# A change to a kernel

A Trainium2 kernel in raw Bass. Each change is traced through the code before it is run; then its result is given, and at the end why.

## The inputs

From the reference program:

~~~python
D_MODEL = 2048
BATCH = 1
SEQ = 256
DEPTH = 1
N_MEM = 256
MEM_HEADS = 4
MEM_HD = 256
BRANCH_WIDTH = 1024
MEM_WIDTH = MEM_HEADS * MEM_HD
HG_HEADS = 8
HG_DK = 128
HG_DV = 128
HG_WIDTH = HG_HEADS * HG_DK
HG_CHUNK = 64
MLA_HEADS = 8
MLA_Q_RANK = 512
MLA_KV_RANK = 512
MLA_NOPE = 128
MLA_ROPE = 64
MLA_V = 128
MLA_QK = MLA_NOPE + MLA_ROPE
MLA_WIDTH = MLA_HEADS * MLA_V
ROPE_THETA = 10000.0
Q_BLOCK = 128
N_BRANCH = 3
D_FF = -(-8 * D_MODEL // (3 * 256)) * 256
ALPHA = (2.0 * DEPTH) ** 0.25
BETA = (8.0 * DEPTH) ** -0.25
LN_EPS = 1e-5
RMS_EPS = 1e-6
IN_SPLITS = (HG_WIDTH, HG_WIDTH, HG_WIDTH, HG_WIDTH, HG_WIDTH,
             MLA_Q_RANK, MLA_KV_RANK, MLA_ROPE, MEM_WIDTH, N_BRANCH * D_MODEL)
IN_WIDTH = sum(IN_SPLITS)
kernel_name = "hybrid_hgrn2_mla_memory_deepnorm_encoder"
_drawn_inputs = setup_inputs
def setup_inputs(seed: int = 0) -> dict:
    key = jax.random.key(seed)
    ks = jax.random.split(key, 24)
    f32 = jnp.float32
    L = DEPTH
    def nrm(k, shape, scale):
        return jax.random.normal(k, shape, f32) * scale
    def gain(k, shape):
        return 1.0 + 0.02 * jax.random.normal(k, shape, f32)
    return {
        "x": nrm(ks[0], (BATCH, SEQ, D_MODEL), 1.0),
        "mem": nrm(ks[1], (BATCH, N_MEM, D_MODEL), 1.0),
        "positions": jnp.tile(jnp.arange(SEQ, dtype=jnp.int32)[None, :], (BATCH, 1)),
        "ln_emb_g": gain(ks[2], (D_MODEL,)),
        "ln_emb_b": nrm(ks[3], (D_MODEL,), 0.02),
        "hgrn_lb_logits": nrm(ks[4], (2, DEPTH + 1, HG_WIDTH), 0.5),
        "w_in": nrm(ks[5], (L, D_MODEL, IN_WIDTH), D_MODEL ** -0.5),
        "hgrn_norm_g": gain(ks[6], (L, HG_DV)),
        "mla_g_cq": gain(ks[7], (L, MLA_Q_RANK)),
        "mla_g_ckv": gain(ks[8], (L, MLA_KV_RANK)),
        "mla_w_uq": nrm(ks[9], (L, MLA_Q_RANK, MLA_HEADS * MLA_QK), MLA_Q_RANK ** -0.5),
        "mla_w_ukv": nrm(ks[10], (L, MLA_KV_RANK, MLA_HEADS * (MLA_NOPE + MLA_V)), MLA_KV_RANK ** -0.5),
        "mem_w_kv": nrm(ks[11], (L, D_MODEL, 2 * MEM_WIDTH), D_MODEL ** -0.5),
        "w_branch": nrm(ks[12], (L, N_BRANCH, BRANCH_WIDTH, D_MODEL), BETA * BRANCH_WIDTH ** -0.5),
        "w_o": nrm(ks[13], (L, D_MODEL, D_MODEL), BETA * D_MODEL ** -0.5),
        "ln1_g": gain(ks[14], (L, D_MODEL)),
        "ln1_b": nrm(ks[15], (L, D_MODEL), 0.02),
        "w_ffn_gate": nrm(ks[16], (L, D_MODEL, D_FF), D_MODEL ** -0.5),
        "w_ffn_up": nrm(ks[17], (L, D_MODEL, D_FF), D_MODEL ** -0.5),
        "w_ffn_down": nrm(ks[18], (L, D_FF, D_MODEL), BETA * D_FF ** -0.5),
        "ln2_g": gain(ks[19], (L, D_MODEL)),
        "ln2_b": nrm(ks[20], (L, D_MODEL), 0.02),
    }
def setup_inputs(seed=0):
    import zlib
    import numpy as np
    out = dict(_drawn_inputs(seed))
    spreads = {}
    factors = {'mem': 3.369,
     'ln_emb_b': 2.709,
     'hgrn_lb_logits': 8.0,
     'hgrn_norm_g': 177.424,
     'mla_g_cq': 8.0,
     'mla_g_ckv': 8.0,
     'mla_w_uq': 3.732,
     'mla_w_ukv': 3.011,
     'mem_w_kv': 3.171,
     'ln1_g': 2.673,
     'ln2_g': 24.731,
     'ln2_b': 24.382,
     'ln1_b': 6.073}
    for name, (base, spread) in spreads.items():
        noise = np.random.default_rng([zlib.crc32(name.encode()), seed]).standard_normal(out[name].shape)
        drawn = base * np.exp(spread * noise) if base else spread * noise
        out[name] = __import__('jax').numpy.asarray(drawn.astype(out[name].dtype))
    for name, factor in factors.items():
        out[name] = (out[name] * factor).astype(out[name].dtype)
    return out
~~~

## The kernel

This version passes the check below. Parts that the changes do not touch are left out, as marked.

~~~python
from contextlib import ExitStack
import numpy as np
import concourse.bass as bass
from concourse import mybir
F32 = mybir.dt.float32
F32R = mybir.dt.float32r
I32 = mybir.dt.int32
ALU = mybir.AluOpType
ACT = mybir.ActivationFunctionType
AX_X = mybir.AxisListType.X
P = 128
D = 2048
T = 256
TT = T // P
KD = D // P
BW = 1024
NB = BW // P
RANK = 512
KR = RANK // P
HEADS = 8
NOPE, ROPE, VD = 128, 64, 128
HALF = ROPE // 2
MEM_HEADS, MEM_HD = 4, 256
DFF = 5632
KF = DFF // P
PIECE = 2048
ALPHA = 2.0 ** 0.25
LN_EPS, RMS_EPS = 1e-5, 1e-6
# ... lines 29 to 31 left out
LEVELS = 8
# ... lines 33 to 40 stand in the diff
for _name, _count in PHASES:
    FIRST[_name] = PIECES
# ... lines 43 to 46 left out
GROUP = {}
_g = 0
for _name, _count in PHASES:
# ... lines 50 to 60 stand in the diff
        self.c, self.i, self.step = c, i, step
    def __add__(self, k):
        return Nth(self.c + k, self.i, self.step)
    def at(self, m):
        assert self.step % m == 0
        return self.c % m
    def over(self, m):
        assert self.step % m == 0
        return self.c // m if self.i is None else self.i * (self.step // m) + self.c // m
    def value(self):
        return self.over(1)
def hg_count(pair, step):
    return 11 * pair + (step if step < 10 else 10)
def encoder_program(nc, stream, mem_t, x, pos, ln_rows, lb_logits, hg_gain, c_gains, inv_freq, identity, level_masks,
# ... lines 75 to 78 left out
    base = -(-nc.sbuf_base // 128) * 128
# ... lines 80 to 87 stand in the diff
    ident = at("ident", 96, [P])
# ... lines 89 to 94 left out
    f_fw = at("f_fw", 104, [HEADS, T])
    f_bw = at("f_bw", 112, [HEADS, T])
    q_hg = at("q_hg", 120, [HEADS, T])
# ... lines 98 to 111 left out
    g_hg = at("g_hg", 128, [HEADS, T])
    q_mem = at("q_mem", 120, [NB, T])
# ... lines 114 to 118 left out
    c_raw = at("c_raw", 180, [2 * KR, T])
    k_rope = at("k_rope", 180, [4, 2, T])
# ... lines 121 to 124 left out
    ym_lo = at("ym_lo", 204, [NB, T], F32R)
# ... lines 126 to 132 stand in the diff
    mem_raw = at("mem_raw", 164, [KD, T])
    mem_hi = at("mem_hi", 180, [KD, T], F32R)
    mem_lo = at("mem_lo", 196, [KD, T], F32R)
    h_tok = at("h_tok", 104, [TT, D])
    ln0_rows = at("ln0_rows", 120, [2, D])
    gate = at("gate", 176, [2, 3, 512])
# ... lines 139 to 146 left out
    def cols(a, b):
        return small[:, a:b]
# ... lines 149 to 152 left out
    hgain = cols(80, 81)
    invf = cols(81, 82)
    cgain = cols(84, 84 + 2 * KR)
    head_rows = cols(92, 96)
    mv = small[:, 96:100].rearrange("p (t k) -> p t k", t=2)
# ... lines 158 to 163 stand in the diff
        side = [ctx.enter_context(nc.psum_tensor(f"side{i}", [P, 512], F32)) for i in range(4)]
        def sem(name):
            return ctx.enter_context(nc.semaphore(name))
        raw_full = [sem(f"raw_full{i}") for i in range(4)]
        h_ready = sem("h_ready")
        l_ready = sem("l_ready")
        piece_used = sem("piece_used")
        pair_free = [sem(f"pair_free{i}") for i in range(2)]
        act_step = sem("act_step")
# ... lines 173 to 179 stand in the diff
        ones_set = sem("ones_set")
        mem_h = sem("mem_h")
        mem_l = sem("mem_l")
# ... lines 183 to 195 left out
        c_squared = sem("c_squared")
        c_summed = sem("c_summed")
        c_var = sem("c_var")
        c_root = sem("c_root")
        c_scaled = sem("c_scaled")
        c_hi_done = sem("c_hi_done")
        c_lo_done = sem("c_lo_done")
        q_rotated = sem("q_rotated")
        k_rotated = sem("k_rotated")
        kz_done = sem("kz_done")
# ... lines 206 to 212 left out
        hg_gated = sem("hg_gated")
# ... lines 214 to 219 stand in the diff
        exped = sem("exped")
# ... lines 221 to 226 left out
        gate_full = [sem(f"gate_full{i}") for i in range(2)]
        merged_sum = sem("merged_sum")
        merged_h = sem("merged_h")
        merged_l = sem("merged_l")
# ... lines 231 to 234 left out
        ff_l = sem("ff_l")
# ... lines 236 to 241 left out
        def wait_taken(eng, g):
            g = g if isinstance(g, Nth) else Nth(g)
            eng.wait_ge(pair_free[g.at(2)], (Nth(g.over(2)) if g.i is None else Nth(g.c // 2, g.i, g.step // 2)).value() + 1)
        def hg_at(n, later):
            k = n - later - HG_SLOT
            return divmod(k, HG_STEPS) if 0 <= k < HG_STEPS * PAIRS else None
        @block.sync
# ... lines 249 to 255 stand in the diff
                rounds = (b - a) // 4
                if rounds > 1:
                    with sp.Fori(0, rounds) as i:
                        for j in range(4):
                            load(Nth(a + j, i, 4))
# ... lines 261 to 271 stand in the diff
                sp.dma_start(ln0_rows[:, r, :], ln_rows[r:r + 1, :].to_broadcast([P, D])).then_inc(rows_in, 16)
            load(Nth(2))
            sp.dma_start(ident[:], identity).then_inc(const_in, 16)
            sp.dma_start(masks[:], level_masks).then_inc(const_in, 16)
            sp.dma_start(small[:, 0:32], lb_logits).then_inc(const_in, 16)
# ... lines 277 to 284 left out
            for t in range(TT):
                sp.dma_start(h_scratch[t * P:(t + 1) * P, :], h_tok[:, t, :]).then_inc(h_saved, 16)
            loads(20, HG_END + 1)
            sp.wait_ge(hg_mult, hg_count(PAIRS - 1, 9) + 1)
            for w in range(4):
# ... lines 290 to 296 stand in the diff
            sp.dma_start(k_mem[:].rearrange("p (u b) t -> p u (b t)", b=2),
                         scratch[U_KM:U_KM + 4].rearrange("u p c -> p u c")).then_inc(mem_back, 16)
# ... lines 299 to 305 stand in the diff
                        load(Nth(first + 3 * cg + b, i, 12))
                        if b == 1:
                            if cg == 0:
                                sp.wait_ge(valued, UNITS_ATTN)
                                for w in range(4):
                                    sp.wait_ge(spilled[w], 16 * (UNITS // 4))
                            wait_taken(sp, Nth(GROUP["branch"] + 3 * (cg - 2) + 2, i, 12))
                            sp.dma_start(gate[:, cg % 2, :, :],
                                         scratch[bass.ds(i * 12 + (U_GATES + 3 * cg), 3)]
                                         .rearrange("u p c -> p u c")).then_inc(gate_full[cg % 2], 16)
            first = FIRST["w_o"]
# ... lines 317 to 327 left out
            for t in range(TT):
                sp.wait_ge(out_rows, t + 1)
                sp.dma_start(out[t * P:(t + 1) * P, :], z[:, t, :]).then_inc(out_done, 16)
            sp.wait_ge(out_done, 16 * TT)
        @block.gpsimd
        def _(pool):
            pool.memset(ones[:], 1.0).then_inc(ones_set, 1)
# ... lines 335 to 341 stand in the diff
                if s == 11:
                    pool.wait_ge(hg_taken, hg_count(p, 9) + 1)
                    o = q_hg[:, 2 * p:2 * p + 2, :]
                    pool.tensor_tensor(dst, o, o, ALU.mult).then_inc(hg_packed_k, 1)
# ... lines 346 to 353 left out
                for hand, src in ((0, pre_c), (1, pre_d)):
                    last = pool.tensor_copy(
# ... lines 356 to 373 stand in the diff
        @block.scalar
        def _(act):
            steps = [0]
            def chain(ins):
                steps[0] += 1
                ins.then_inc(act_step, 1)
# ... lines 380 to 391 stand in the diff
                    if w >= 4:
                        act.wait_ge(spilled[w % 4], 16 * (w // 4))
                    if token_major:
                        src = pair[g % 2][:, j, :]
                        dst = spill[:, w % 4, :]
# ... lines 397 to 403 stand in the diff
                    else:
                        chain(ins)
                    act.dma_start(scratch[w], spill[:, w % 4, :]).then_inc(spilled[w % 4], 16)
# ... lines 407 to 422 stand in the diff
                if n == 3:
# ... lines 424 to 429 left out
                if LN_SLOT < n <= LN_SLOT + 8:
                    b = n - 1 - LN_SLOT
                    act.wait_ge(turned, b + 1)
# ... lines 433 to 446 stand in the diff
                    if 2 <= j <= 8 and j % 2 == 0:
                        if name == "f_fw" and j == 2:
# ... lines 449 to 452 left out
                if j in (4, 8):
                    c = j // 4 - 1
                    take(n, GROUP["i_hg"] + c, v_hg[:, :, c * 512:(c + 1) * 512], ACT.Copy, 512)
                j = n - FIRST["c_q"]
# ... lines 457 to 466 stand in the diff
                for name, dst in (("uq_nope", q_nope), ("uk", k_nope)):
                    j = n - FIRST[name]
                    if 1 <= j <= 2:
                        for b in range(2):
# ... lines 471 to 477 stand in the diff
                if 1 <= j <= 2:
                    take(n, GROUP["uv"] + j - 1, v_mla[:, :, (j - 1) * 512:j * 512], ACT.Copy, 512)
# ... lines 480 to 490 stand in the diff
                    k = hg_count(p, s)
# ... lines 492 to 503 left out
                now = hg_at(n, 3)
# ... lines 505 to 511 stand in the diff
            def attention(n):
# ... lines 513 to 531 left out
                if u is not None:
# ... lines 533 to 535 left out
                    else:
                        b = 2 * (u - HEADS)
                        act.activation(yc_hi[:, b:b + 2, :], side[3][:].rearrange("p (k t) -> p k t", k=2), ACT.Copy)\
                           .then_inc(y_h, 1)
# ... lines 540 to 551 stand in the diff
                                           merged[:, cg % 2, :].rearrange("p (b t) -> p b t", b=2), ACT.Copy)\
                               .then_inc(merged_h, 1)
# ... lines 554 to 560 stand in the diff
            norm_root(2)
            for b in range(8):
                act.wait_ge(turned, 8 + b + 1)
                t, k = b // 4, 4 * (b % 4)
# ... lines 565 to 573 stand in the diff
                        wait_taken(act, Nth(g - 1, i, 2))
                        act.activation(silu[:].rearrange("p (b t) -> p b t", b=2), pair[g % 2][:, :, 0:T], ACT.Silu)\
                           .then_inc(pair_free[g % 2], 1)
                    if j == 3:
                        wait_taken(act, Nth(g + 1, i, 2))
# ... lines 579 to 585 stand in the diff
        def _(dve):
            steps = [0]
            def chain(ins):
                steps[0] += 1
                ins.then_inc(dve_step, 1)
# ... lines 591 to 607 stand in the diff
                chain(last)
                chain(dve.bn_aggr(mv[:, t, :], stats[:, t, :, :].rearrange("p c k -> p (c k)")))
            def want_root():
                dve.tensor_scalar(rstd, mv[:, :, 1], LN_EPS, None, ALU.add).then_inc(var_ready, 1)
# ... lines 612 to 658 left out
            def hg_make(p, s):
# ... lines 660 to 693 left out
                if s < 8:
                    at_ = 2 * T - 4 * T // (2 * w)
                    for tot, f in ((tot_fw, f_fw), (tot_bw, f_bw)):
                        pairs = totals(tot, f)
                        flat = tot[:].rearrange("p h t -> p (h t)")
# ... lines 699 to 705 stand in the diff
# ... lines 706 to 729 left out
            def attention(n):
# ... lines 731 to 746 left out
                if u is not None:
# ... lines 748 to 751 left out
                    else:
                        b = 2 * (u - HEADS)
                        dve.tensor_tensor(yc_lo[:, b:b + 2, :], side[3][:].rearrange("p (k t) -> p k t", k=2),
                                          yc_hi[:, b:b + 2, :].bitcast(F32), ALU.subtract).then_inc(y_l, 1)
            def slot(n):
                if n == 1:
                    for t in range(TT):
# ... lines 759 to 765 stand in the diff
# ... lines 766 to 772 left out
                for d, (name, f) in enumerate((("f_fw", f_fw), ("f_bw", f_bw))):
                    j = n - FIRST[name]
                    if 2 <= j <= 8 and j % 2 == 0:
                        wait_taken(dve, GROUP[name] + j // 2 - 1)
                        for h in (j - 2, j - 1):
                            last = dve.tensor_scalar(f[:, h, :], f[:, h, :], lb_rest[:, d, h:h + 1], lb[:, d, h:h + 1],
# ... lines 779 to 794 stand in the diff
                        dve.wait_ge(c_hi_done, j + 1)
                        dve.tensor_tensor(c_lo[:, s, :], c_raw[:, s, :], c_hi[:, s, :].bitcast(F32), ALU.subtract)\
                           .then_inc(c_lo_done, 1)
# ... lines 798 to 818 left out
# ... lines 819 to 846 stand in the diff
                        free = pair_free[group.at(2)]
                        if b == 0:
                            dve.tensor_tensor(acc, src, by, ALU.mult).then_inc(free, 1)
                            wait_taken(dve, group)
                        else:
# ... lines 852 to 857 left out
                            else:
                                dve.tensor_tensor(acc, acc, prod, ALU.add).then_inc(merged_sum, 1)
                                dve.wait_ge(merged_h, i * 4 + (cg + 1))
                                dst = bass.ds(i * 8 + 2 * cg, 2)
# ... lines 862 to 873 left out
            def want_root_of_sums(last):
                chain(last)
                for t in range(TT):
                    ins = dve.bn_aggr(mv[:, t, :], stats[:, t, :, :].rearrange("p c k -> p (c k)"))
                chain(ins)
# ... lines 879 to 885 stand in the diff
# ... lines 886 to 891 left out
            n = FIRST["ffn"]
# ... lines 893 to 899 stand in the diff
                        dve.tensor_tensor(ff[:].rearrange("p (b t) -> p b t", b=2), pair[(g0 + 1) % 2][:, :, 0:T],
                                          silu[:].rearrange("p (b t) -> p b t", b=2), ALU.mult).then_inc(pair_free[(g0 + 1) % 2], 1)
                        dve.wait_ge(ff_h, i + 1)
                        dst = bass.ds(i * 2, 2)
                        dve.tensor_tensor(ff_lo[:, dst, :], ff[:].rearrange("p (b t) -> p b t", b=2),
                                          ff_hi[:, dst, :].bitcast(F32), ALU.subtract).then_inc(ff_l, 1)
# ... lines 906 to 913 stand in the diff
# ... lines 914 to 918 left out
        def _(pe):
            def begin(n):
                pe.wait_ge(l_ready, n.value() + 1)
            def begin_group(g):
                g = g if isinstance(g, Nth) else Nth(g)
# ... lines 924 to 931 stand in the diff
                    pe.matmul(out, w_hi[:, k, f], hi[:, a, :], start=first and k == 0, stop=False)
                    pe.matmul(out, w_hi[:, k, f], lo[:, a, :], start=False, stop=False)
# ... lines 934 to 941 stand in the diff
# ... lines 942 to 947 left out
            def f_piece(n, g, half, hi, lo, halves=2):
                begin(n)
                if half == 0:
                    begin_group(g)
                for b in range(2):
                    mm = features(n, pair[g.at(2)][:, b, 0:T], 256, b * P, 8, 8 * half, hi, lo, half == 0,
                                  half == halves - 1)
                mm.then_inc(piece_used, 1)
# ... lines 956 to 966 left out
            def turn(b, src, k0, rows):
# ... lines 968 to 971 left out
                for j in range(4):
# ... lines 973 to 979 stand in the diff
# ... lines 980 to 1050 left out
            def after(n):
# ... lines 1052 to 1058 stand in the diff
                        for b in range(KR):
                            mm = pe.matmul(side[2][:, 0:T], ones[:], c_sq[:, b, :], start=b == 0, stop=b == KR - 1)
                        mm.then_inc(c_summed, 1)
                now = hg_at(n, 1)
                if now:
                    hg_multiply(*now)
                attention(n)
# ... lines 1066 to 1090 stand in the diff
                    n = FIRST[name] + j
# ... lines 1092 to 1099 left out
            for r in range(2):
                n = Nth(FIRST["k_rope"] + r)
                begin(n)
# ... lines 1103 to 1108 stand in the diff
            with pe.Fori(0, 2) as i:
# ... lines 1110 to 1116 stand in the diff
            pe.wait_ge(turned_l, 16)
# ... lines 1118 to 1124 stand in the diff
    w_mem, w_branch, w_o = inputs["mem_w_kv"][0], inputs["w_branch"][0], inputs["w_o"][0]
    w_gate, w_up, w_down = inputs["w_ffn_gate"][0], inputs["w_ffn_up"][0], inputs["w_ffn_down"][0]
    at, begin = 0, {}
    for name, width in (("q", BW), ("i", BW), ("f_fw", BW), ("f_bw", BW), ("g", BW), ("c_q", RANK), ("c_kv", RANK),
                        ("k_rope", ROPE), ("q_mem", BW), ("gates", 3 * D)):
        begin[name] = at
# ... lines 1131 to 1135 left out
    def features(w, c0, width):
        for c in range(c0, c0 + width, 256):
            for half in range(2):
                yield cut(w, 8 * half, 8, slice(c, c + 256))
    def tokens(w, c0, width, quarters=4):
# ... lines 1141 to 1146 left out
    rope = uq + NOPE + np.arange(HALF)
# ... lines 1148 to 1158 stand in the diff
    for part in (0, NOPE):
        for four in range(2):
# ... lines 1161 to 1166 stand in the diff
    for c in range(0, D, 256):
# ... lines 1168 to 1210 left out
~~~

## The check

Each version is built for the chip and then run in the instruction-level simulator with its race detector on. The run must end, and the outputs must be finite and agree with the reference within bounds. A version can fail by a data race, a semaphore race, a deadlock, NaN or inf, wrong values, a read of memory that it has not written, or a refusal by the build. The simulator fills memory that was never written with NaN and refuses most reads of bytes that still belong to an earlier tile.

## Change 1, to the kernel above

~~~diff
--- before.py
+++ after.py
@@ -33,8 +33,8 @@
 PI_A, PI_B = 6.28125, 0.0019350051879882812
 PI_C = 2 * np.pi - PI_A - PI_B
 ROUND = 12582912.0
-PHASES = [("mem_k", 8), ("mem_v", 8), ("q_mem", 8), ("g_hg", 8), ("f_fw", 8), ("f_bw", 8), ("q_hg", 8), ("i_hg", 8),
-          ("c_q", 4), ("c_kv", 4), ("uq_nope", 2), ("uq_rope", 1), ("uk", 2), ("uv", 2), ("k_rope", 2),
+PHASES = [("mem_k", 8), ("mem_v", 8), ("c_q", 4), ("c_kv", 4), ("f_fw", 8), ("f_bw", 8), ("q_hg", 8), ("i_hg", 8),
+          ("uq_nope", 2), ("uq_rope", 1), ("uk", 2), ("uv", 2), ("k_rope", 2), ("q_mem", 8), ("g_hg", 8),
           ("gates", 48), ("branch", 24), ("w_o", 16), ("ffn", 88), ("down", 44)]
 FIRST = {}
 PIECES = 0
@@ -50,11 +50,13 @@
     GROUP[_name] = _g
     _g += GROUPS[_name]
 U_KM, U_VM, U_QM, U_G, U_GATES = 0, 4, 8, 12, 16
+LOOK = 2
 UNITS = U_GATES + 24
 LN_SLOT = 5
-HG_SLOT, HG_STEPS, PAIRS = 57, 12, 4
+HG_SLOT, HG_STEPS, PAIRS = FIRST["i_hg"] + 1, 13, 4
 HG_END = HG_SLOT + HG_STEPS * PAIRS + 3
-ATTN_SLOTS = [84 + 3 * u for u in range(HEADS)] + [114 + 3 * u for u in range(MEM_HEADS)]
+ATTN_SLOTS = [FIRST["q_mem"] + 4 + 4 * u for u in range(HEADS)] + [HG_END + 10 + 3 * u for u in range(MEM_HEADS)]
+assert ATTN_SLOTS[-1] + 4 < FIRST["branch"]
 UNITS_ATTN = len(ATTN_SLOTS)
 class Nth:
     def __init__(self, c, i=None, step=0):
@@ -80,8 +82,8 @@
     def at(name, kb, shape, dt=F32):
         return nc.alloc_sbuf_tensor_at(name, [P] + shape, dt, offset=base + int(kb * KB))
     raw = at("raw", 0, [4, PIECE])
-    weight_hi = at("weight_hi", 32, [2, PIECE], F32R)
-    weight_lo = at("weight_lo", 48, [2, PIECE], F32R)
+    weight_lo = at("weight_lo", 0, [4, PIECE], F32R)
+    weight_hi = at("weight_hi", 32, [4, PIECE], F32R)
     act_hi = at("act_hi", 64, [KD, T], F32R)
     act_lo = at("act_lo", 80, [KD, T], F32R)
     ln2_rows = at("ln2_rows", 64, [2, D])
@@ -126,7 +128,8 @@
     yc_hi = at("yc_hi", 160, [NB, T], F32R)
     yc_lo = at("yc_lo", 168, [NB, T], F32R)
     spill = at("spill", 212, [4, 512])
-    c_sq = at("c_sq", 212, [KR, T])
+    c_sq = at("c_sq", 136, [KR, T])
+    c_rs = at("c_rs", 140, [T])
     rope_x = at("rope_x", 212, [2, 2, T])
     rope_t = at("rope_t", 216, [2, 2, T])
     prob = at("prob", 220, [2, T])
@@ -158,6 +161,7 @@
     rstd = cols(100, 102)
     row_max = cols(104, 106)
     row_sum = cols(106, 108)
+    spare = cols(108, 109)
     stats = small[:, 128:176].rearrange("p (t c k) -> p t c k", t=2, c=4)
     with ExitStack() as ctx:
         pair = [ctx.enter_context(nc.psum_tensor(f"pair{i}", [P, 2, 512], F32)) for i in range(2)]
@@ -173,7 +177,7 @@
         dve_step = sem("dve_step")
         pool_step = sem("pool_step")
         spilled = [sem(f"spilled{i}") for i in range(4)]
-        mem_in = [sem(f"mem_in{i}") for i in range(2)]
+        mem_in = [sem(f"mem_in{i}") for i in range(8)]
         x_in = [sem(f"x_in{i}") for i in range(2)]
         rows_in = sem("rows_in")
         const_in = sem("const_in")
@@ -214,6 +218,8 @@
         yh_h = sem("yh_h")
         yh_l = sem("yh_l")
         g_back = sem("g_back")
+        g_open = sem("g_open")
+        gates_open = sem("gates_open")
         mem_back = sem("mem_back")
         scored = sem("scored")
         maxed = sem("maxed")
@@ -249,7 +255,7 @@
         def _(sp):
             def load(n):
                 if n.c >= 4:
-                    sp.wait_ge(l_ready, (n + -3).value())
+                    sp.wait_ge(piece_used, (n + -3).value())
                 src = stream[n.c] if n.i is None else stream[bass.ds(n.value(), 1)].rearrange("o p c -> p (o c)")
                 sp.dma_start(raw[:, n.at(4), :], src).then_inc(raw_full[n.at(4)], 16)
             def loads(a, b):
@@ -261,11 +267,13 @@
                     a += 4 * rounds
                 for n in range(a, b):
                     load(Nth(n))
-            half = KD // 2
-            sp.dma_start(mem_raw[:, 0:half, :], mem_t[:, 0:half, :]).then_inc(mem_in[0], 16)
-            load(Nth(0))
-            sp.dma_start(mem_raw[:, half:KD, :], mem_t[:, half:KD, :]).then_inc(mem_in[1], 16)
-            load(Nth(1))
+            for c in range(8):
+                two = slice(2 * c, 2 * c + 2)
+                sp.dma_start(mem_raw[:, two, :], mem_t[:, two, :]).then_inc(mem_in[c], 16)
+                if c == 0:
+                    load(Nth(0))
+                if c == 3:
+                    load(Nth(1))
             for t in range(TT):
                 sp.dma_start(h_tok[:, t, :], x[t * P:(t + 1) * P, :]).then_inc(x_in[t], 16)
             for r in range(2):
@@ -290,7 +298,7 @@
                 sp.wait_ge(spilled[w], 16 * (U_G // 4 + 1))
             sp.dma_start(g_hg[:].rearrange("p (u b) t -> p u (b t)", b=2),
                          scratch[U_G:U_G + 4].rearrange("u p c -> p u c")).then_inc(g_back, 16)
-            loads(HG_END + 1, HG_END + 7)
+            loads(HG_END + 1, HG_END + 8)
             sp.wait_ge(yh_l, 1)
             sp.dma_start(q_mem[:].rearrange("p (u b) t -> p u (b t)", b=2),
                          scratch[U_QM:U_QM + 4].rearrange("u p c -> p u c")).then_inc(mem_back, 16)
@@ -299,7 +307,7 @@
             sp.dma_start(v_mem[:].rearrange("p j t c -> p (j t) c"),
                          scratch[U_VM:U_VM + 4].rearrange("u p c -> p u c")).then_inc(mem_back, 16)
             first = FIRST["branch"]
-            loads(HG_END + 7, first)
+            loads(HG_END + 8, first)
             with sp.Fori(0, 2) as i:
                 for cg in range(4):
                     for b in range(3):
@@ -335,7 +343,7 @@
             def hg_pack_k(p, s):
                 k = hg_count(p, s)
                 dst = k_hat[:, k % 2]
-                if s == 10:
+                if s in (10, 12):
                     return
                 if k >= 2:
                     pool.wait_ge(hg_mult, k - 1)
@@ -356,18 +364,14 @@
                         dst.rearrange("p h (b e c) -> p (h b) e c", e=2, c=w)[:, :, hand, :],
                         src[:].rearrange("p h (b e c) -> p (h b) e c", e=2, c=w)[:, :, hand, :])
                 last.then_inc(hg_packed_k, 1)
+            for j in range(2):
+                for g in range(2):
+                    wait_taken(pool, GROUP["c_q"] + 2 * j + g)
+                if j:
+                    pool.wait_ge(c_summed, j)
+                c = c_raw[:, KR * j:KR * (j + 1), :]
+                pool.tensor_tensor(c_sq[:], c, c, ALU.mult).then_inc(c_squared, 1)
             for n in range(HG_SLOT, HG_END + 1):
-                if n == 68 or n == 72:
-                    j = (n - 68) // 4
-                    for g in range(2):
-                        wait_taken(pool, GROUP["c_q"] + 2 * j + g)
-                    if j == 0:
-                        for w in range(4):
-                            pool.wait_ge(spilled[w], 16 * (U_GATES // 4))
-                    else:
-                        pool.wait_ge(c_summed, j)
-                    c = c_raw[:, KR * j:KR * (j + 1), :]
-                    pool.tensor_tensor(c_sq[:], c, c, ALU.mult).then_inc(c_squared, 1)
                 now = hg_at(n, 0)
                 if now:
                     hg_pack_k(*now)
@@ -380,12 +384,10 @@
                 act.wait_ge(act_step, steps[0])
             def split_hi(n):
                 act.wait_ge(raw_full[n.at(4)], (Nth(n.c // 4, n.i, n.step // 4).value() + 1) * 16)
-                if n.c >= 2:
-                    act.wait_ge(piece_used, (n + -1).value())
-                act.activation(weight_hi[:, n.at(2), :], raw[:, n.at(4), :], ACT.Copy).then_inc(h_ready, 1)
+                act.activation(weight_hi[:, n.at(4), :], raw[:, n.at(4), :], ACT.Copy).then_inc(h_ready, 1)
             def ended(n):
                 act.wait_ge(piece_used, n.value() if isinstance(n, Nth) else n)
-            def spill_group(n, g, unit, func, token_major=False):
+            def spill_group(n, g, unit, token_major=False):
                 ended(n)
                 for j in range(2 if token_major else 1):
                     w = unit + j
@@ -397,7 +399,7 @@
                     else:
                         src = pair[g % 2][:, :, 0:T]
                         dst = spill[:, w % 4, :].rearrange("p (b t) -> p b t", b=2)
-                    ins = act.activation(dst, src, func)
+                    ins = act.activation(dst, src, ACT.Copy)
                     if j == (1 if token_major else 0):
                         ins.then_inc(pair_free[g % 2], 1)
                         wait_taken(act, g)
@@ -407,16 +409,16 @@
             def take(n, g, dst, func, columns=T):
                 ended(n)
                 act.activation(dst, pair[g % 2][:, :, 0:columns], func).then_inc(pair_free[g % 2], 1)
-            half = KD // 2
-            for c in range(2):
+            for c in range(8):
+                two = slice(2 * c, 2 * c + 2)
                 act.wait_ge(mem_in[c], 16)
-                act.activation(mem_hi[:, c * half:(c + 1) * half, :], mem_raw[:, c * half:(c + 1) * half, :], ACT.Copy)\
-                   .then_inc(mem_h, 1)
+                act.activation(mem_hi[:, two, :], mem_raw[:, two, :], ACT.Copy).then_inc(mem_h, 1)
                 if c == 0:
                     split_hi(Nth(0))
             split_hi(Nth(1))
+            split_hi(Nth(2))
             def slot(n):
-                split_hi(Nth(n + 1))
+                split_hi(Nth(n + LOOK))
                 if n == 1:
                     act.wait_ge(var_ready, 1)
                     act.activation(rstd, rstd, ACT.Sqrt).then_inc(root_ready, 1)
@@ -433,14 +435,16 @@
                     t, k = b // 4, 4 * (b % 4)
                     act.activation(act_hi[:, k:k + 4, t * P:(t + 1) * P],
                                    side[b % 4][:].rearrange("p (k t) -> p k t", k=4), ACT.Copy).then_inc(turned_h, 1)
-                for name, unit, func in (("mem_k", U_KM, ACT.Copy), ("q_mem", U_QM, ACT.Copy),
-                                         ("g_hg", U_G, ACT.Sigmoid)):
+                for name, unit, count in (("mem_k", U_KM, 8), ("q_mem", U_QM, 8), ("g_hg", U_G, 8),
+                                          ("gates", U_GATES, 48)):
                     j = n - FIRST[name]
-                    if 2 <= j <= 8 and j % 2 == 0:
-                        spill_group(n, GROUP[name] + j // 2 - 1, unit + j // 2 - 1, func)
+                    if 2 <= j <= count and j % 2 == 0:
+                        if name == "q_mem" and j == 2:
+                            act.wait_ge(kz_done, 1)
+                        spill_group(n, GROUP[name] + j // 2 - 1, unit + j // 2 - 1)
                 j = n - FIRST["mem_v"]
                 if j in (4, 8):
-                    spill_group(n, GROUP["mem_v"] + j // 4 - 1, U_VM + 2 * (j // 4 - 1), ACT.Copy, True)
+                    spill_group(n, GROUP["mem_v"] + j // 4 - 1, U_VM + 2 * (j // 4 - 1), True)
                 for name, dst, func in (("f_fw", f_fw, ACT.Sigmoid), ("f_bw", f_bw, ACT.Sigmoid),
                                         ("q_hg", q_hg, ACT.Silu)):
                     j = n - FIRST[name]
@@ -457,10 +461,10 @@
                 if 2 <= j <= 8 and j % 2 == 0:
                     take(n, GROUP["c_q"] + j // 2 - 1, c_raw[:, j - 2:j, :], ACT.Copy)
                 for j in range(2):
-                    if n == 69 + 4 * j:
+                    if n == FIRST["c_q"] + 5 + 4 * j:
                         act.wait_ge(c_var, j + 1)
-                        act.activation(rope_t[:, 1, 0, :], rope_t[:, 1, 0, :], ACT.Sqrt).then_inc(c_root, 1)
-                    if n == 70 + 4 * j:
+                        act.activation(c_rs[:], c_rs[:], ACT.Sqrt).then_inc(c_root, 1)
+                    if n == FIRST["c_q"] + 6 + 4 * j:
                         act.wait_ge(c_scaled, j + 1)
                         act.activation(c_hi[:, KR * j:KR * (j + 1), :], c_raw[:, KR * j:KR * (j + 1), :], ACT.Copy)\
                            .then_inc(c_hi_done, 1)
@@ -471,7 +475,8 @@
                             take(n, GROUP[name] + 2 * (j - 1) + b, dst[:, 4 * (j - 1) + 2 * b:4 * (j - 1) + 2 * b + 2, :],
                                  ACT.Copy)
                 if n == FIRST["uq_rope"] + 1:
-                    act.wait_ge(c_lo_done, 1)
+                    for w in range(4):
+                        act.wait_ge(spilled[w], 16 * 2)
                     for b in range(2):
                         take(n, GROUP["uq_rope"] + b, rope_x[:, b, :, :], ACT.Copy)
                 j = n - FIRST["uv"]
@@ -480,11 +485,6 @@
                 if n == FIRST["k_rope"] + 2:
                     act.wait_ge(q_rotated, 1)
                     take(n, GROUP["k_rope"], rope_x[:, 0, :, :], ACT.Copy)
-                j = n - FIRST["gates"]
-                if 2 <= j <= 48 and j % 2 == 0:
-                    if j == 2:
-                        act.wait_ge(kz_done, 1)
-                    spill_group(n, GROUP["gates"] + j // 2 - 1, U_GATES + j // 2 - 1, ACT.Sigmoid)
                 now = hg_at(n, 0)
                 if now and now[1] <= 8:
                     p, s = now
@@ -505,7 +505,10 @@
                 if now and now[1] == 11:
                     act.wait_ge(hg_taken, hg_count(*now) + 1)
                     act.activation(hg_rs[:], hg_rs[:], ACT.Sqrt).then_inc(hg_root, 1)
-                if n == HG_END + 3:
+                if n == HG_END + 2:
+                    act.wait_ge(g_back, 16)
+                    act.activation(g_hg[:], g_hg[:], ACT.Sigmoid).then_inc(g_open, 1)
+                if n == HG_END + 4:
                     act.wait_ge(hg_gated, 1)
                     act.activation(yh_hi[:], q_hg[:], ACT.Copy).then_inc(yh_h, 1)
                 attention(n)
@@ -540,12 +543,15 @@
             for n in range(1, FIRST["branch"]):
                 slot(n)
             n = FIRST["branch"]
-            split_hi(Nth(n + 1))
-            spill_group(n, GROUP["gates"] + 23, UNITS - 1, ACT.Sigmoid)
+            split_hi(Nth(n + LOOK))
+            spill_group(n, GROUP["gates"] + 23, UNITS - 1)
             with act.Fori(0, 2) as i:
                 for cg in range(4):
                     for b in range(3):
-                        split_hi(Nth(n + 2 + 3 * cg + b, i, 12))
+                        split_hi(Nth(n + 1 + LOOK + 3 * cg + b, i, 12))
+                        if b == 0:
+                            act.wait_ge(gate_full[cg % 2], (i * 2 + (cg // 2 + 1)) * 16)
+                            act.activation(gate[:, cg % 2], gate[:, cg % 2], ACT.Sigmoid).then_inc(gates_open, 1)
                         if b == 2:
                             act.wait_ge(merged_sum, i * 4 + (cg + 1))
                             act.activation(act_hi[:, bass.ds(i * 8 + 2 * cg, 2), :],
@@ -554,7 +560,7 @@
             n = FIRST["w_o"]
             with act.Fori(0, 4) as i:
                 for j in range(4):
-                    split_hi(Nth(n + 2 + j, i, 4))
+                    split_hi(Nth(n + 1 + LOOK + j, i, 4))
             def norm_root(k):
                 act.wait_ge(var_ready, k)
                 act.activation(rstd, rstd, ACT.Sqrt).then_inc(root_ready, 1)
@@ -565,9 +571,10 @@
                 act.activation(act_hi[:, k:k + 4, t * P:(t + 1) * P],
                                side[b % 4][:].rearrange("p (k t) -> p k t", k=4), ACT.Copy).then_inc(turned_h, 1)
             n = FIRST["ffn"]
+            act.activation(spare, hgain, ACT.Silu)
             with act.Fori(0, 22) as i:
                 for j in range(4):
-                    split_hi(Nth(n + 2 + j, i, 4))
+                    split_hi(Nth(n + 1 + LOOK + j, i, 4))
                     if j == 1:
                         g = GROUP["ffn"]
                         ended(Nth(n + 2, i, 4))
@@ -579,7 +586,7 @@
                         act.activation(ff_hi[:, bass.ds(i * 2, 2), :], ff[:].rearrange("p (b t) -> p b t", b=2),
                                        ACT.Copy).then_inc(ff_h, 1)
             n = FIRST["down"]
-            for m in range(n + 2, PIECES):
+            for m in range(n + 1 + LOOK, PIECES):
                 split_hi(Nth(m))
             norm_root(3)
         @block.vector
@@ -591,17 +598,17 @@
                 dve.wait_ge(dve_step, steps[0])
             def split_lo(n):
                 dve.wait_ge(h_ready, (n + 1).value())
-                dve.tensor_tensor(weight_lo[:, n.at(2), :], raw[:, n.at(4), :], weight_hi[:, n.at(2), :].bitcast(F32),
+                dve.tensor_tensor(weight_lo[:, n.at(4), :], raw[:, n.at(4), :], weight_hi[:, n.at(4), :].bitcast(F32),
                                   ALU.subtract).then_inc(l_ready, 1)
-            half = KD // 2
-            for c in range(2):
+            for c in range(8):
                 dve.wait_ge(mem_h, c + 1)
-                s = slice(c * half, (c + 1) * half)
-                dve.tensor_tensor(mem_lo[:, s, :], mem_raw[:, s, :], mem_hi[:, s, :].bitcast(F32), ALU.subtract)\
+                two = slice(2 * c, 2 * c + 2)
+                dve.tensor_tensor(mem_lo[:, two, :], mem_raw[:, two, :], mem_hi[:, two, :].bitcast(F32), ALU.subtract)\
                    .then_inc(mem_l, 1)
                 if c == 0:
                     split_lo(Nth(0))
             split_lo(Nth(1))
+            split_lo(Nth(2))
             def row_stats(t, src):
                 for c in range(4):
                     last = dve.bn_stats(stats[:, t, c, :], src[:, t, c * 512:(c + 1) * 512])
@@ -699,7 +706,7 @@
                         last = dve.tensor_tensor(flat[:, at_:at_ + 2 * n], pairs[:, :, 0], pairs[:, :, 1], ALU.mult)
                 last.then_inc(hg_made, 1)
             def hg_take(p, s):
-                if s == 10:
+                if s in (10, 12):
                     return
                 k = hg_count(p, s)
                 bank = side[k % 2]
@@ -759,7 +766,7 @@
                         dve.wait_ge(x_in[t], 16)
                         row_stats(t, h_tok)
                     want_root()
-                split_lo(Nth(n + 1))
+                split_lo(Nth(n + LOOK))
                 if n == 2:
                     dve.wait_ge(rows_in, 32)
                     norm_rows(1, h_tok, ln0_rows, h_done)
@@ -779,16 +786,16 @@
                                                      ALU.mult, ALU.add)
                         last.then_inc(f_done, 1)
                 for j in range(2):
-                    if n == 69 + 4 * j:
+                    if n == FIRST["c_q"] + 5 + 4 * j:
                         dve.wait_ge(c_summed, j + 1)
-                        dve.tensor_scalar(rope_t[:, 1, 0, :], side[2][:, 0:T], 1.0 / RANK, RMS_EPS, ALU.mult, ALU.add)\
+                        dve.tensor_scalar(c_rs[:], side[2][:, 0:T], 1.0 / RANK, RMS_EPS, ALU.mult, ALU.add)\
                            .then_inc(c_var, 1)
-                    if n == 70 + 4 * j:
+                    if n == FIRST["c_q"] + 6 + 4 * j:
                         dve.wait_ge(c_root, j + 1)
-                        chain(dve.reciprocal(rope_t[:, 1, 0, :], rope_t[:, 1, 0, :]))
+                        chain(dve.reciprocal(c_rs[:], c_rs[:]))
                         for b in range(KR * j, KR * (j + 1)):
                             last = dve.scalar_tensor_tensor(out=c_raw[:, b, :], in0=c_raw[:, b, :],
-                                                            scalar=cgain[:, b:b + 1], in1=rope_t[:, 1, 0, :],
+                                                            scalar=cgain[:, b:b + 1], in1=c_rs[:],
                                                             op0=ALU.mult, op1=ALU.mult)
                         last.then_inc(c_scaled, 1)
                         s = slice(KR * j, KR * (j + 1))
@@ -819,28 +826,28 @@
                 now = hg_at(n, 4)
                 if now and now[1] == 11:
                     hg_norm(now[0])
-                if n == HG_END + 2:
-                    dve.wait_ge(g_back, 16)
+                if n == HG_END + 3:
+                    dve.wait_ge(g_open, 1)
                     dve.wait_ge(hg_normed, 4)
                     dve.tensor_tensor(q_hg[:], q_hg[:], g_hg[:], ALU.mult).then_inc(hg_gated, 1)
-                if n == HG_END + 4:
+                if n == HG_END + 5:
                     dve.wait_ge(yh_h, 1)
                     dve.tensor_tensor(yh_lo[:], q_hg[:], yh_hi[:].bitcast(F32), ALU.subtract).then_inc(yh_l, 1)
                 attention(n)
             for n in range(1, FIRST["branch"]):
                 slot(n)
             n = FIRST["branch"]
-            split_lo(Nth(n + 1))
+            split_lo(Nth(n + LOOK))
             g0 = GROUP["branch"]
             with dve.Fori(0, 2) as i:
                 for cg in range(4):
                     acc = merged[:, cg % 2, :].rearrange("p (b t) -> p b t", b=2)
                     for b in range(3):
                         j = 3 * cg + b
-                        split_lo(Nth(n + 2 + j, i, 12))
+                        split_lo(Nth(n + 1 + LOOK + j, i, 12))
                         dve.wait_ge(piece_used, (Nth(n + 1 + j, i, 12)).value())
                         if b == 0:
-                            dve.wait_ge(gate_full[cg % 2], (i * 2 + (cg // 2 + 1)) * 16)
+                            dve.wait_ge(gates_open, i * 4 + (cg + 1))
                         src = pair[(g0 + j) % 2][:, :, 0:T]
                         by = gate[:, cg % 2, b, :].rearrange("p (b t) -> p b t", b=2)
                         group = Nth(g0 + j, i, 12)
@@ -879,7 +886,7 @@
                 want_root()
             for c in range(4):
                 for j in range(4):
-                    split_lo(Nth(n + 2 + 4 * c + j))
+                    split_lo(Nth(n + 1 + LOOK + 4 * c + j))
                 if c == 0:
                     dve.wait_ge(z_in, 16)
                 dve.wait_ge(piece_used, n + 4 * c + 4)
@@ -893,7 +900,7 @@
             g0 = GROUP["ffn"]
             with dve.Fori(0, 22) as i:
                 for j in range(4):
-                    split_lo(Nth(n + 2 + j, i, 4))
+                    split_lo(Nth(n + 1 + LOOK + j, i, 4))
                     if j == 3:
                         dve.wait_ge(piece_used, Nth(n + 4, i, 4).value())
                         wait_taken(dve, Nth(g0, i, 2))
@@ -906,8 +913,8 @@
             n = FIRST["down"]
             g0 = GROUP["down"]
             for m in range(n + 1, PIECES + 1):
-                if m + 1 < PIECES:
-                    split_lo(Nth(m + 1))
+                if m + LOOK < PIECES:
+                    split_lo(Nth(m + LOOK))
                 if (m - n) % 11 == 0:
                     c = (m - n) // 11 - 1
                     dve.wait_ge(piece_used, m)
@@ -924,8 +931,8 @@
                 if g.c >= 2:
                     wait_taken(pe, g + -2)
             def features(n, out, width, column, kts, k0, hi, lo, first, last):
-                w_hi = weight_hi[:, n.at(2), :].rearrange("p (k c) -> p k c", c=width)
-                w_lo = weight_lo[:, n.at(2), :].rearrange("p (k c) -> p k c", c=width)
+                w_hi = weight_hi[:, n.at(4), :].rearrange("p (k c) -> p k c", c=width)
+                w_lo = weight_lo[:, n.at(4), :].rearrange("p (k c) -> p k c", c=width)
                 for k in range(kts):
                     f = slice(column, column + P)
                     a = k0 + k
@@ -934,8 +941,8 @@
                     mm = pe.matmul(out, w_lo[:, k, f], hi[:, a, :], start=False, stop=last and k == kts - 1)
                 return mm
             def tokens(n, g, k0, hi, lo, first, last):
-                w_hi = weight_hi[:, n.at(2), :].rearrange("p (k c) -> p k c", c=512)
-                w_lo = weight_lo[:, n.at(2), :].rearrange("p (k c) -> p k c", c=512)
+                w_hi = weight_hi[:, n.at(4), :].rearrange("p (k c) -> p k c", c=512)
+                w_lo = weight_lo[:, n.at(4), :].rearrange("p (k c) -> p k c", c=512)
                 begin(n)
                 for t in range(TT):
                     out = pair[g % 2][:, t, :]
@@ -973,7 +980,7 @@
                     mm = pe.transpose(side[b % 4][:, j * P:(j + 1) * P], src[:, t, (k + j) * P:(k + j + 1) * P], ident[:])
                 mm.then_inc(turned, 1)
             def hg_multiply(p, s):
-                if s == 10:
+                if s in (10, 12):
                     return
                 k = hg_count(p, s)
                 bank = side[k % 2]
@@ -1052,7 +1059,7 @@
                 if LN_SLOT <= n < LN_SLOT + 8:
                     turn(n - LN_SLOT, h_tok, 0, h_done)
                 for j in range(2):
-                    if n == 68 + 4 * j:
+                    if n == FIRST["c_q"] + 4 + 4 * j:
                         pe.wait_ge(c_squared, j + 1)
                         if j:
                             pe.wait_ge(c_var, j)
@@ -1066,25 +1073,36 @@
             def f_phase(name, count, hi, lo):
                 for j in range(count):
                     n = FIRST[name] + j
+                    if name == "mem_k":
+                        pe.wait_ge(mem_l, 4 * (j % 2) + 4)
                     f_piece(Nth(n), Nth(GROUP[name] + j // 2), j % 2, hi, lo)
                     after(n)
             def t_phase(name, count, quarters, hi, lo):
                 for j in range(count):
                     n = FIRST[name] + j
+                    if name == "w_o" and j < quarters:
+                        pe.wait_ge(merged_l, 2 * j + 2)
+                    if name == "down" and j < quarters:
+                        pe.wait_ge(ff_l, 2 * j + 2)
                     t_piece(Nth(n), GROUP[name] + j // quarters, j % quarters, quarters, hi, lo)
                     after(n)
             pe.wait_ge(const_in, 16 * 8)
             pe.wait_ge(ones_set, 1)
-            pe.wait_ge(mem_l, 2)
             f_phase("mem_k", 8, mem_hi, mem_lo)
             t_phase("mem_v", 8, 4, mem_hi, mem_lo)
             pe.wait_ge(turned_l, 8)
-            with pe.Fori(0, 10) as i:
-                for j in range(4):
-                    f_piece(Nth(FIRST["q_mem"] + j, i, 4), Nth(GROUP["q_mem"] + j // 2, i, 2), j % 2, act_hi, act_lo)
-            t_phase("i_hg", 8, 4, act_hi, act_lo)
             f_phase("c_q", 4, act_hi, act_lo)
             f_phase("c_kv", 4, act_hi, act_lo)
+            f_piece(Nth(FIRST["f_fw"]), Nth(GROUP["f_fw"]), 0, act_hi, act_lo)
+            after(FIRST["f_fw"])
+            f_piece(Nth(FIRST["f_fw"] + 1), Nth(GROUP["f_fw"]), 1, act_hi, act_lo)
+            f_piece(Nth(FIRST["f_fw"] + 2), Nth(GROUP["f_fw"] + 1), 0, act_hi, act_lo)
+            f_piece(Nth(FIRST["f_fw"] + 3), Nth(GROUP["f_fw"] + 1), 1, act_hi, act_lo)
+            with pe.Fori(0, 5) as i:
+                for j in range(4):
+                    f_piece(Nth(FIRST["f_fw"] + 4 + j, i, 4), Nth(GROUP["f_fw"] + 2 + j // 2, i, 2), j % 2, act_hi,
+                            act_lo)
+            t_phase("i_hg", 8, 4, act_hi, act_lo)
             for name, c in (("uq_nope", 0), ("uq_rope", 0), ("uk", 1)):
                 pe.wait_ge(c_lo_done, c + 1)
                 for j in range(GROUPS[name] // 2):
@@ -1103,6 +1121,8 @@
                 features(n, pair[GROUP["k_rope"] % 2][:, r, 0:T], P, 0, KD, 0, act_hi, act_lo, True, True)\
                     .then_inc(piece_used, 1)
                 after(n.c)
+            f_phase("q_mem", 8, act_hi, act_lo)
+            f_phase("g_hg", 8, act_hi, act_lo)
             f_phase("gates", 48, act_hi, act_lo)
             pe.wait_ge(yh_l, 1)
             pe.wait_ge(y_l, UNITS_ATTN)
@@ -1110,7 +1130,6 @@
                 for j in range(12):
                     hi, lo = ((yh_hi, yh_lo), (ym_hi, ym_lo), (yc_hi, yc_lo))[j % 3]
                     f_piece(Nth(FIRST["branch"] + j, i, 12), Nth(GROUP["branch"] + j, i, 12), 0, hi, lo, 1)
-            pe.wait_ge(merged_l, 8)
             t_phase("w_o", 16, 4, act_hi, act_lo)
             for b in range(8):
                 turn(b, z, 8, h_done)
@@ -1118,7 +1137,6 @@
             with pe.Fori(0, 22) as i:
                 for j in range(4):
                     f_piece(Nth(FIRST["ffn"] + j, i, 4), Nth(GROUP["ffn"] + j // 2, i, 2), j % 2, act_hi, act_lo)
-            pe.wait_ge(ff_l, 22)
             t_phase("down", 44, 11, ff_hi, ff_lo)
 def _pieces(inputs):
     w_in, w_uq, w_ukv = inputs["w_in"][0], inputs["mla_w_uq"][0], inputs["mla_w_ukv"][0]
@@ -1148,11 +1166,11 @@
     ukv = heads[:, None] * (NOPE + VD)
     yield from features(w_mem, 0, BW)
     yield from tokens(w_mem, BW, BW)
-    for name in ("q_mem", "g", "f_fw", "f_bw", "q"):
+    yield from features(w_in, begin["c_q"], RANK)
+    yield from features(w_in, begin["c_kv"], RANK)
+    for name in ("f_fw", "f_bw", "q"):
         yield from features(w_in, begin[name], BW)
     yield from tokens(w_in, begin["i"], BW)
-    yield from features(w_in, begin["c_q"], RANK)
-    yield from features(w_in, begin["c_kv"], RANK)
     for four in range(2):
         yield cut(w_uq, 0, KR, nope[4 * four:4 * four + 4].ravel())
     yield cut(w_uq, 0, KR, np.concatenate([rope.ravel(), (rope + HALF).ravel()]))
@@ -1161,6 +1179,8 @@
             yield cut(w_ukv, 0, KR, (ukv + part + np.arange(P))[4 * four:4 * four + 4].ravel())
     for r in range(2):
         yield cut(w_in, 0, KD, np.tile(begin["k_rope"] + r * HALF + np.arange(HALF), 4))
+    yield from features(w_in, begin["q_mem"], BW)
+    yield from features(w_in, begin["g"], BW)
     for c in range(0, D, 256):
         for b in range(3):
             yield from features(w_in, begin["gates"] + b * D + c, 256)
~~~

### Trace

1. Hunks in order.
- PHASES: order changes. FIRST becomes mem_k 0, mem_v 8, c_q 16, c_kv 20, f_fw 24, f_bw 32, q_hg 40, i_hg 48, uq_nope 56, uq_rope 58, uk 59, uv 61, k_rope 63, q_mem 65, g_hg 73, gates 81, branch 129, w_o 153, ffn 169, down 257.
- LOOK = 2, HG_SLOT 49, HG_STEPS 13, HG_END 104, ATTN_SLOTS 69..97 and 114..123.
- `weight_lo` lies over `raw` at 0 KB; both weight buffers get four slots.
- `c_sq` to 136 KB, new `c_rs` at 140, new `spare` column 108.
- `mem_in` has eight semaphores; `g_open` and `gates_open` are new.
- SP: `load` waits on `piece_used`; memory arrives in eight chunks; HG_END+7 becomes HG_END+8.
- Pool: squares before the HG loop; step 12 skipped.
- ACT: splits run LOOK ahead; spills are plain copies; sigmoid moves to `g_hg` and `gate` after reload; a dummy Silu.
- DVE: the same look-ahead, `c_rs`, `g_open` and `gates_open`.
- PE: `at(4)`, finer waits for mem_l, merged_l and ff_l, reordered phases.
- Piece generator: reordered.

2. Piece order. Do the generator and PHASES agree? Generator: mem features, mem tokens, c_q, c_kv, f_fw, f_bw, q, i tokens, uq, rope, ukv, k_rope, q_mem, g, gates. PHASES lists the same. The PE peels pieces 24..27 (groups 10, 11), then five trips of four cover 28..47 with groups 12..21. Consistent.

3. In-place weight slots. Can load n overwrite a live slot? `sp.wait_ge(piece_used, (n + -3).value())`: load 4 needs piece_used 1, so piece 0 is finished. The PE had waited on l_ready, DVE on h_ready, ACT on raw_full, so every reader of the slot is behind that count. `weight_hi` slot n%4 is rewritten only after raw_full of piece n, hence also after piece n-4. DVE subtracts from `raw` into the same bytes, element onto element with identical patterns; fp32 with two SBUF inputs has no 2-port mode in the Trainium skill's VectorE page, so no half-split order arises. Ordered.

4. Memory chunks. mem_k piece j waits mem_l 4 for the even half and 8 for the odd half. Chunks are two k-tiles each, so 4 means k-tiles 0..7. Piece 0 uses 0..7, piece 1 uses 8..15. Covered.

5. Compressed-vector norm. ACT takes groups 6..9 at slots 18..24. Pool squares after groups 6, 7; the PE sums in after(20), and after(24) is called explicitly for piece 24. DVE writes `c_rs` at slot 21, ACT roots it, DVE uses it at 22; j=1 repeats at 25 and 26. The second write of `c_sq` waits c_summed 1. The `side[2]` reuse waits c_var 1. What else lies at 136..141 KB is in lines left out; `ln0_rows` ends at 136.

6. Rope over spill. `rope_x` at 212 is written at slot 59 after `act.wait_ge(spilled[w], 16 * 2)`: units 0..7 give two spills per column. The next spill, unit 8 at slot 67, waits kz_done. That holds as far as printed.

7. HG start. Is `v_hg` ready? It is taken at slots 52 and 56. The PE's step-9 multiply of pair 0 comes at slot 59, after groups 24 and 25 have begun, which waited groups 22 and 23 taken. Whether earlier steps read `v_hg` is in lines left out.

8. SP around HG_END. loads reach 104, then SP waits hg_mult(3, 9), met at PE slot 98. ACT at slot 98 needs piece 100, present. g spills (units 12..15) finish at slot 81. SP then loads 105..111. yh_l comes from DVE slot 109, which first runs split_lo(111): 111 is the last load before `sp.wait_ge(yh_l, 1)`. It just fits. ACT's g_back wait at 106, g_open to DVE at 107, hg_gated to ACT at 108 and yh_h to DVE at 109 form no cycle.

9. The same question at the branch: which loads precede SP's next blocking waits? `loads(HG_END + 8, first)` covers 112..128. In the loop, `load(Nth(first + 3 * cg + b, i, 12))` gives 129 at b=0 and 130 at b=1. Then, with cg=0 and b=1, SP runs `sp.wait_ge(valued, UNITS_ATTN)` and `sp.wait_ge(spilled[w], 16 * (UNITS // 4))`. UNITS is 40, so each of the four needs 160, ten spills. Load 131 belongs to b=2, behind these waits.

10. Who makes the tenth spill of column 3? Units 3, 7, ..., 39. ACT's slot loop ends at n=128, j=47 for gates; the last even j is 46, unit 16+22=38. Unit 39 is made only by `spill_group(n, GROUP["gates"] + 23, UNITS - 1)` after the loop.

11. The line in front of it is now `split_hi(Nth(n + LOOK))` with n=129: piece 131. It waits raw_full[131%4=3] >= (131//4+1)*16 = 528. Slot 3 has received pieces 3, 7, ..., 127: 32 loads, 512. The missing 16 are load 131's. ACT is in program order, so unit 39 is not spilled before that wait passes. SP is in program order, so load 131 is not issued before spilled[3] reaches 160; it stands at 144. Each waits on the other.

12. Does anything break the ring? Only `load` increments raw_full, and only spill DMAs issued by ACT increment spilled. The earlier form split 130 there, and 130 is loaded before SP's wait. The look-ahead grew by one here without the SP wait moving. Other queues do not help: the PE waits for l_ready of later pieces, DVE for h_ready 132 in split_lo(131). No schedule escapes.

13. Later places. `gates_open` counts i*4+cg+1, matching DVE's wait. Gate reuse waits for DVE's group two steps back. w_o waits merged_l 2j+2 for its first four quarters, and down waits ff_l 2j+2 for eleven, up to 22: complete. `spare` is a fresh column. None of these is reached.

14. Weighing: steps 2 to 8 leave only unseen layout as a doubt. Steps 9 to 12 give a certain cycle between SP and ACT at the start of the branch phase. The forecast is a hang there.

Verdict before the run: it deadlocks (chance of passing: 3 in 100).

### Result

The version deadlocked.

~~~text
DeadlockException: Deadlock detected!
simulate(): machine quiescent with 42 timeline(s) still parked — deadlock:
  core 0 I-11513: parked on SemWait { wait: SyncWait { sync_type: semaphore, id: 96, ant_name: Some("barrier_Pool_Activation_PE_DVE_SP_gather"), wait_mode: sem_ge_imm, wait_value: Some(4), wait_reg: None }, receive_overhead_ns: 8 }
  core 0 I-11533: parked on SemWait { wait: SyncWait { sync_type: semaphore, id: 115, ant_name: Some("spilled3"), wait_mode: sem_ge_imm, wait_value: Some(160), wait_reg: None }, receive_overhead_ns: 0 }
  core 0 I-1578: parked on SemWait { wait: SyncWait { sync_type: semaphore, id: 103, ant_name: Some("raw_full3"), wait_mode: sem_ge_imm, wait_value: Some(528), wait_reg: None }, receive_overhead_ns: 8 }
  core 0 I-2869: parked on SemWait { wait: SyncWait { sync_type: semaphore, id: 104, ant_name: Some("h_ready"), wait_mode: sem_ge_imm, wait_value: Some(132), wait_reg: None }, receive_overhead_ns: 7 }
  core 0 I-9132: parked on SemWait { wait: SyncWait { sync_type: semaphore, id: 107, ant_name: Some("pair_free0"), wait_mode: sem_ge_reg, wait_value: None, wait_reg: Some("PE_tmp_9129") }, receive_overhead_ns: 29 }
[cut]
~~~

## Trying a fix

Steps 9 to 12 found it: `spilled3` at 160 is SP's wait, `raw_full3` at 528 is ACT's split of piece 131, and `h_ready` at 132 is DVE behind it. The message is cut. Unit 39 must be spilled before that split.

~~~diff
--- before.py
+++ after.py
@@ -544,6 +544,6 @@
                 slot(n)
             n = FIRST["branch"]
+            spill_group(n, GROUP["gates"] + 23, UNITS - 1)
             split_hi(Nth(n + LOOK))
-            spill_group(n, GROUP["gates"] + 23, UNITS - 1)
             with act.Fori(0, 2) as i:
                 for cg in range(4):
~~~

Unit 39 needs `piece_used` 129, and pieces up to 130 are already split, so its spill raises `spilled3` to 160 without load 131. SP then issues the gate load and 131. In the branch loop every split's load precedes the SP wait that depends on it, and the count of splits is unchanged. The risk is a second fault: the later phases have not run yet, and SP's lines around `w_o` are left out. Chance of passing: 82 in 100.

The patched version passed the check.

The run confirms that unit 39 needs nothing of piece 131, and that no later phase hides a fault the check finds; it was not run on a chip. The patch cures the cycle. ACT gives up splitting 131 before piece 128 has ended, at this one place. "must be spilled before that split" is too strong: SP issuing load 131 ahead of its waits would also serve.

## Why change 1 failed

The deciding rule is that each engine runs its own stream in order, so a wait holds back everything written after it, and in the printed lines neither wait has another incrementer. Before the change ACT split `n + 1`, piece 130, at this place, which SP had already loaded ahead of its waits. A chip would hang too; not run.

The trace in hindsight. Steps 9 to 11 decided it, and their numbers recount. Step 12 is false in "the PE waits for l_ready of later pieces": DVE's slot 128 splits 130, so `l_ready` for piece 130 is met. PE is likely held at piece 130 by `pair_free0`, which the spill of the last gates group would raise. Step 12's claim for DVE holds. Step 5's layout of 136 to 141 KB, step 7's earlier readers of `v_hg` and step 13's "fresh column" rest partly on left-out lines; the patched version's pass leaves no sign of trouble there in the simulator.

To carry over. When a look-ahead over streamed pieces grows, recheck every place where the loading queue blocks on work that the consumer does only after its new, further piece: either that piece is loaded before the block, or the work is done before the piece is awaited.
